# A change to a kernel

A Trainium2 kernel in Tile. Each change is traced through the code before it is run; then its result is given, and at the end why.

## The inputs

From the reference program:

~~~python
D_MODEL = 2048
BATCH = 1
SEQ = 256
DEPTH = 1
MEM_LEN = 256
RMS_EPS = 1e-6
A_HEADS = 12
A_HEAD_DIM = 128
A_WIDTH = A_HEADS * A_HEAD_DIM
MOBA_BLOCK = 256
MOBA_TOPK = 3
MOBA_Q_CHUNK = 32
REL_BUCKETS = 32
REL_MAX_DIST = 128
B_HEAD_DIM = 64
B_WIDTH = 1536
B_HEADS = B_WIDTH // B_HEAD_DIM
DECAY_LORA = max(32, int(round(1.8 * math.sqrt(D_MODEL) / 32)) * 32)
AAA_LORA = DECAY_LORA
LNX_EPS = 64e-5
C_HEADS = 4
C_HEAD_DIM = 256
C_WIDTH = C_HEADS * C_HEAD_DIM
N_BRANCHES = 3
IN_SPLITS = (3 * A_WIDTH, A_WIDTH, 3 * B_WIDTH, B_WIDTH, DECAY_LORA, AAA_LORA, C_WIDTH, C_WIDTH, N_BRANCHES * D_MODEL)
IN_WIDTH = sum(IN_SPLITS)
kernel_name = 'hybrid_moba_rwkv7_mem_block'
_first_inputs = setup_inputs
_narrow_inputs = setup_inputs
~~~

The reference program's inputs, by name, type and shape:

~~~text
x: float32 [1, 256, 2048]
mem: float32 [1, 256, 2048]
rel_bias: float32 [32, 12]
norm_g: float32 [1, 2048]
mem_norm_g: float32 [1, 2048]
w_in: float32 [1, 2048, 20672]
rw_mu_r: float32 [1, 1536]
rw_mu_k: float32 [1, 1536]
rw_mu_v: float32 [1, 1536]
rw_mu_w: float32 [1, 96]
rw_mu_a: float32 [1, 96]
rw_w0: float32 [1, 1536]
rw_w_decay2: float32 [1, 96, 1536]
rw_a0: float32 [1, 1536]
rw_w_aaa2: float32 [1, 96, 1536]
rw_k_k: float32 [1, 1536]
rw_k_a: float32 [1, 1536]
rw_r_k: float32 [1, 24, 64]
rw_lnx_w: float32 [1, 1536]
rw_lnx_b: float32 [1, 1536]
w_mem_kv: float32 [1, 2048, 2048]
w_proj_a: float32 [1, 1536, 2048]
w_proj_b: float32 [1, 1536, 2048]
w_proj_c: float32 [1, 1024, 2048]
w_out: float32 [1, 2048, 2048]
final_norm_g: float32 [2048]
~~~

## The kernel

This version passes the check below.

~~~python
import math
from collections import deque
from contextlib import ExitStack
import numpy as np
import concourse.bass as bass
import concourse.tile as tile
from concourse import mybir
from concourse._compat import with_exitstack
FT = mybir.dt.float32
FR = mybir.dt.float32r
AF = mybir.ActivationFunctionType
OP = mybir.AluOpType
AX = mybir.AxisListType
T = 256
D = 2048
HA = 12
BW = 1536
NG = 6
KC = 4
CW = 256
NEG = -1.0e30
DECAY = -math.exp(-0.5)
def bucket_onehot():
    dist = 255 - np.arange(256)
    nf = np.maximum(dist, 16).astype(np.float32)
    large = 16 + (np.log(nf / np.float32(16)) / np.float32(math.log(8.0)) * np.float32(16)).astype(np.int32)
    b = np.where(dist < 16, dist, np.minimum(large, 31))
    return (np.arange(32)[:, None] == b[None, :]).astype(np.float32)
@with_exitstack
def tile_hybrid(ctx: ExitStack, tc: tile.TileContext, x, mem, rel_bias, norm_g, mem_norm_g, w_in,
                mu_r, mu_k, mu_v, mu_w, mu_a, w0, w_decay2, a0, w_aaa2, k_k, k_a, r_k, lnx_w, lnx_b,
                w_mem_kv, w_proj_a, w_proj_b, w_proj_c, w_out, final_norm_g, onehot, out):
    nc = tc.nc
    pe, act, dve, pool = nc.tensor, nc.scalar, nc.vector, nc.gpsimd
    const = ctx.enter_context(tc.tile_pool(name="const", bufs=1))
    big = ctx.enter_context(tc.tile_pool(name="big", bufs=1))
    wp = ctx.enter_context(tc.tile_pool(name="wp", bufs=1))
    stat = ctx.enter_context(tc.tile_pool(name="stat", bufs=2))
    psum = ctx.enter_context(tc.tile_pool(name="psum", bufs=1, space=bass.MemoryType.PSUM))
    dram = ctx.enter_context(tc.tile_pool(name="dram", bufs=1, space=bass.MemoryType.DRAM))
    ctx.enter_context(tc.manual_schedule())
    def ps_main():
        return psum.tile([128, 512], FT, name="pm", bufs=4)
    def ps_side():
        return psum.tile([128, 512], FT, name="psd", bufs=4)
    hT = big.tile([128, 16, 2, 256], FR, name="hT")
    ya = big.tile([128, 12, 256], FT, name="ya")
    yb = big.tile([128, 12, 256], FT, name="yb")
    p0 = ExitStack()
    xp = p0.enter_context(tc.tile_pool(name="xp", bufs=1))
    x_sb = xp.tile([128, 2, D], FT, name="x_sb")
    xv = x[0].rearrange("(t p) d -> p t d", p=128)
    for h in range(2):
        for t in range(2):
            cs = slice(h * D // 2, (h + 1) * D // 2)
            (nc.scalar if t else nc.sync).dma_start(x_sb[:, t, cs], xv[:, t, cs])
    ident = const.tile([128, 128], FT, name="ident")
    pool.memset(ident, 1.0)
    pool.affine_select(ident, ident, pattern=[[1, 128]], compare_op=OP.is_equal, fill=0.0,
                       base=0, channel_multiplier=-1)
    epsc = const.tile([128, 2], FT, name="epsc")
    pool.memset(epsc[:, 0:1], 1e-6)
    pool.memset(epsc[:, 1:2], 64e-5)
    warm = const.tile([128, 1], FT, name="warm")
    def load_sqrt():
        act.activation(warm, epsc[:, 0:1], AF.Sqrt)
    load_sqrt()
    def flat(ap):
        n = 1
        for s in ap.shape:
            n *= s
        return bass.AP(tensor=ap.tensor, offset=ap.offset, ap=[[128, n // 128], [1, 128]])
    PC = {}
    def load_params(which, tag, eng):
        prow = xp.tile([128, 128], FT, name="prow" + tag)
        if tag == "2":
            pool.memset(prow, 0.0)
        r0 = 0
        for nm, ap, n in which:
            if n:
                eng.dma_start(prow[r0:r0 + n, :], flat(ap))
            else:
                eng.dma_start(prow[r0:r0 + 1, 0:96], ap)
                n = 1
            PC[nm] = (tag, r0)
            r0 += n
        return prow
    par = {}
    def turn_params(prow, tag, n=128):
        p = ps_side()
        pe.transpose(p[:, 0:n], prow[0:n], ident[0:n, 0:n])
        par[tag] = const.tile([128, n], FT, name="par" + tag)
        dve.tensor_copy(par[tag], p[:, 0:n])
    def pcol(nm, i, n=128):
        tag, c = PC[nm]
        return par[tag][0:n, c + i:c + i + 1]
    prow1 = load_params((("g", norm_g, 16),), "1", pool)
    prow2 = load_params((("mur", mu_r, 12), ("muk", mu_k, 12), ("muv", mu_v, 12), ("a0", a0, 12),
                         ("kk", k_k, 12), ("ka", k_a, 12), ("rk", r_k, 12), ("lnb", lnx_b, 12), ("w0", w0, 12), ("mg", mem_norm_g, 16),
                         ("muw", mu_w, 0), ("mua", mu_a, 0)), "2", pool)
    def rsqrt_a(ss, n, scale, eps, tag):
        s = stat.tile([128, n], FT, name="rs_s" + tag)
        act.activation(s, ss, AF.Sqrt, scale=scale, bias=epsc[:, eps:eps + 1])
        v = stat.tile([128, n], FT, name="rs_v" + tag)
        dve.tensor_scalar(v, ss, scale, (1e-6, 64e-5)[eps], op0=OP.mult, op1=OP.add)
        return v, s
    def rsqrt_b(v, s, n, tag):
        r = stat.tile([128, n], FT, name="rs_r" + tag)
        dve.reciprocal(r, s)
        dve.tensor_tensor(s, r, r, OP.mult)
        dve.scalar_tensor_tensor(s, s, -0.5, v, op0=OP.mult, op1=OP.mult)
        dve.scalar_tensor_tensor(r, s, 1.5, r, op0=OP.add, op1=OP.mult)
        return r
    def turned(src, g_nm, dst, k):
        p = ps_side()
        pv = p.rearrange("p (a t c) -> p a t c", a=2, t=2)
        for a in range(2):
            for t in range(2):
                pe.transpose(pv[:, a, t], src[:, t, (k + a) * 128:(k + a + 1) * 128], ident)
        def fin():
            for a in range(2):
                g = pcol(g_nm, k + a)
                act.activation(dst[:, k + a, 0], two(p)[:, a], AF.Copy, scale=g)
            for a in range(2):
                g = pcol(g_nm, k + a)
                dve.scalar_tensor_tensor(dst[:, k + a, 1], two(p)[:, a], g, dst[:, k + a, 0].bitcast(FT),
                                         op0=OP.mult, op1=OP.subtract)
        return fin
    def norm_T(src, g_nm, dst, scr):
        ss = stat.tile([128, 2], FT, name="nt_ss")
        sp = stat.tile([128, 2, 2], FT, name="nt_sp")
        H = D // 2
        for h in range(2):
            for t in range(2):
                q = src[:, t, h * H:(h + 1) * H]
                if t:
                    dve.scalar_tensor_tensor(scr[:, t], q, 1.0, q, op0=OP.mult, op1=OP.mult, accum_out=sp[:, t, h:h + 1])
                else:
                    act.activation(scr[:, t], q, AF.Square, accum_out=sp[:, t, h:h + 1])
            yield 1
        dve.tensor_reduce(ss, sp, AX.X, OP.add)
        v, s = rsqrt_a(ss, 2, 1.0 / D, 0, "n")
        rstd = rsqrt_b(v, s, 2, "n")
        for h in range(2):
            cs = slice(h * H, (h + 1) * H)
            act.activation(src[:, 0, cs], src[:, 0, cs], AF.Copy, scale=rstd[:, 0:1])
            dve.tensor_scalar(src[:, 1, cs], src[:, 1, cs], rstd[:, 1:2], None, op0=OP.mult)
        yield 2
        for k in range(0, 16, 2):
            turned(src, g_nm, dst, k)()
            yield 1
    def split(dst, src):
        act.activation(dst[:, :, 0], src, AF.Copy)
        dve.tensor_tensor(dst[:, :, 1], src, dst[:, :, 0].bitcast(FT), OP.subtract)
    flags = {}
    lanes = []
    clock = [0]
    def add_lane(gen, rest=0):
        lanes.append([clock[0] + rest, gen])
    def later(rest, fn, *a):
        def g():
            fn(*a)
            yield 1
        add_lane(g(), rest)
    def step_lanes():
        clock[0] += 1
        for ln in list(lanes):
            if ln[0] > clock[0]:
                continue
            try:
                d = next(ln[1])
                ln[0] = clock[0] + (d or 1)
            except StopIteration:
                lanes.remove(ln)
    def force(*keys):
        n = 0
        while not all(k in flags for k in keys):
            step_lanes()
            n += 1
            assert n < 3000, (keys, "stuck")
    def drain():
        n = 0
        while lanes:
            step_lanes()
            n += 1
            assert n < 3000, "stuck"
    def wait(*keys):
        while not all(k in flags for k in keys):
            yield 1
    class Job:
        def __init__(self, w, c0, n, kt, a, evac, mode="fm", m=128, before=None, pre=None, add=dve):
            self.w, self.c0, self.n, self.kt, self.a = w, c0, n, kt, a
            self.evac, self.mode, self.m, self.before, self.pre, self.add = evac, mode, m, before, pre, add
    RAWA, SPA = 3, 3
    seq = []
    at = {"dma": 0, "split": 0}
    raws, wts = {}, {}
    def issue_dma():
        i = at["dma"]
        j, c = seq[i]
        r = wp.tile([128, KC, CW], FT, name="raw", bufs=RAWA)
        W = j.w.shape[-1]
        nc.sync.dma_start(r[:, :, 0:j.n], bass.AP(tensor=j.w.tensor, offset=j.w.offset + c * KC * 128 * W + j.c0,
                                                  ap=[[W, 128], [128 * W, KC], [1, j.n]]))
        raws[i] = r
        at["dma"] += 1
    def issue_split(eng=dve, hold=None):
        i = at["split"]
        j, c = seq[i]
        w = wp.tile([128, KC, 2, CW], FR, name="wt", bufs=SPA + 1)
        r = raws.pop(i)
        act.activation(w[:, :, 0, 0:j.n], r[:, :, 0:j.n], AF.Copy)
        def low():
            eng.tensor_tensor(w[:, :, 1, 0:j.n], r[:, :, 0:j.n], w[:, :, 0, 0:j.n].bitcast(FT), OP.subtract)
        if hold is None:
            low()
        else:
            hold.append(low)
        wts[i] = w
        at["split"] += 1
    def prefetch(i, lim):
        while True:
            if at["dma"] < len(seq) and at["dma"] - at["split"] < RAWA:
                issue_dma()
            elif at["split"] < min(at["dma"], i + SPA + 1, lim):
                issue_split()
            else:
                break
    def products(j, ps, f, c, w):
        a = j.a() if callable(j.a) else j.a
        for k in range(KC):
            kt = c * KC + k
            first, last = kt == 0, kt == j.kt - 1
            if j.mode == "fm":
                hi, lo = (w[:, k, x, f * j.m:(f + 1) * j.m] for x in range(2))
                both, top = a[:, kt].rearrange("p x n -> p (x n)"), a[:, kt, 0]
            else:
                hi, lo = (a[:, kt, x, f * 128:(f + 1) * 128] for x in range(2))
                both, top = w[:, k].rearrange("p x n -> p (x n)"), w[:, k, 0]
            if j is seq[-1][0]:
                for n, (l, r) in enumerate(((hi, w[:, k, 0]), (hi, w[:, k, 1]), (lo, w[:, k, 0]))):
                    pe.matmul(ps[:, 0:256], l, r, start=first and n == 0, stop=last and n == 2)
                continue
            pe.matmul(ps[0:j.m], hi, both, start=first, stop=last, skip_group_check=True)
            pe.matmul(ps[0:j.m, 256:512], lo, top, start=False, stop=last, skip_group_check=True)
    def take(j, ps, f):
        if f == 0:
            j.t = wp.tile([128, 2, 256], FT, name="et")
            j.dst, j.done = j.evac(j.t)
        t = j.t[0:j.m, f]
        act.activation(t, ps[0:j.m, 256:512], AF.Copy)
        if j.mode == "out":
            dve.tensor_tensor(j.dst[f], ps[:, 0:256], j.dst[f], OP.add)
            dve.tensor_tensor(j.dst[f], j.dst[f], t, OP.add)
        elif j.add is pool:
            act.activation(j.dst[f], ps[0:j.m, 0:256], AF.Copy)
            pool.tensor_tensor(j.dst[f], j.dst[f], t, OP.add)
        else:
            dve.tensor_tensor(j.dst[f], ps[0:j.m, 0:256], t, OP.add)
        if f == 1:
            j.done()
    kept = []
    def issue_mm(i):
        j, c = seq[i]
        if c == 0:
            if j.before:
                j.before()
            j.ps = [None, None]
        if j.pre:
            j.pre(c)
        end = c == j.kt // KC - 1
        w = wts.pop(i)
        if j is seq[-1][0]:
            kept.append(w)
            if c == 0:
                j.ps[0] = ps_main()
            products(j, j.ps[0], 0, c, w)
            if end:
                out_half(0, j.ps[0])
                ps = ps_main()
                for cc, ww in enumerate(kept):
                    products(j, ps, 1, cc, ww)
                out_half(1, ps)
            return
        for f in range(2):
            if c == 0:
                j.ps[f] = ps_main()
            products(j, j.ps[f], f, c, w)
            if end:
                take(j, j.ps[f], f)
    def two(p):
        return p.rearrange("p (a t) -> p a t", a=2)
    w_in2, wm2 = w_in[0], w_mem_kv[0]
    QA, KA, VA, ZA = 0, 1536, 3072, 4608
    RB, KB, VB, ZB = 6144, 7680, 9216, 10752
    LW, QC, ZC, GT = 12288, 12480, 13504, 14528
    E = {}
    p1 = ExitStack()
    def open_p1():
        nm = [0]
        rw = p1.enter_context(tc.tile_pool(name="rw", bufs=1))
        E["rw"] = rw
        for k, sh in (("GS", [128, 8, 4, 128]), ("XF", [128, 8, 128]), ("X64", [64, 8, 64]),
                      ("S", [128, 2, 128])):
            E[k] = rw.tile(sh, FT, name=k)
        pool.memset(E["GS"][64:128, :, :, 0:64], 0.0)
        for k in ("XF", "X64", "S"):
            pool.memset(E[k], 0.0)
        for k in ("lw", "la"):
            E[k] = rw.tile([96, 256], FT, name=k + "_t")
    msk = const.tile([128, 2, 128], FT, name="msk")
    ones = const.tile([128, 1], FT, name="ones")
    fd = dram.tile([HA, 385], FT, name="fd")
    def consts_lane():
        rb = xp.tile([32, HA], FT, name="rb")
        oh = xp.tile([32, 256], FT, name="oh")
        pool.dma_start(rb, rel_bias)
        pool.dma_start(oh, onehot)
        pool.memset(msk, 1.0)
        pool.affine_select(msk[:, 0], msk[:, 0], pattern=[[1, 128]], compare_op=OP.is_gt, fill=0.0,
                           base=0, channel_multiplier=-1)
        pool.affine_select(msk[:, 1], msk[:, 1], pattern=[[1, 128]], compare_op=OP.is_ge, fill=0.0,
                           base=0, channel_multiplier=-1)
        pool.tensor_copy(msk[64:128, :, 0:64], msk[64:128, :, 64:128])
        pool.memset(ones, 1.0)
        fb = xp.tile([HA, 385], FT, name="fb")
        pool.memset(fb[:, 256:385], NEG)
        yield 1
        turn_params(prow2, "2")
        for nm in ("a0", "w0"):
            c = PC[nm][1]
            dve.tensor_scalar(par["2"][:, c:c + 12], par["2"][:, c:c + 12], 0.5, None, op0=OP.mult)
        p = ps_side()
        pe.matmul(p[0:HA, 0:256], rb, oh, start=True, stop=True)
        dve.tensor_copy(fb[:, 0:256], p[0:HA, 0:256])
        pool.dma_start(fd, fb)
        yield 1
    def shift_lerp(dst, d, mu, done, m=128):
        raw = E["rw"].tile([128, 2, 257], FT, name="lraw")
        pool.memset(raw[0:m, :, 0:1], 0.0)
        def fin():
            for i in range(2):
                dve.scalar_tensor_tensor(dst[i], d[0:m, i], mu[i], raw[0:m, i, 1:257], op0=OP.mult, op1=OP.add)
            done()
        def got():
            pool.tensor_tensor(d[0:m], raw[0:m, :, 0:256], raw[0:m, :, 1:257], OP.subtract)
            later(2, fin)
        return [raw[0:m, i, 1:257] for i in range(2)], got
    def lora_evac(d):
        p0.close()
        open_p1()
        def done():
            act.activation(E["lw"], E["lw"], AF.Tanh)
            flags["lora"] = True
        return shift_lerp([E["lw"], E["la"]], d, [pcol("muw", 0, 96), pcol("mua", 0, 96)], done, m=96)
    St = {}
    def rkv_evac(g, nm, mu):
        def f(d):
            if g:
                force(("rkv_free", g - 1))
            t = E["rw"].tile([128, 2, 256], FT, name=nm)
            St[nm, g] = t
            def done():
                flags[nm, g] = True
            return shift_lerp([t[:, 0], t[:, 1]], d, [pcol(mu, 2 * g), pcol(mu, 2 * g + 1)], done)
        return f
    def silu_evac(g, nm, free):
        def f(t):
            if g:
                force((free, g - 1))
            z = E["rw"].tile([128, 2, 256], FT, name=nm)
            St[nm, g] = z
            def fin():
                dve.tensor_tensor(z, z, t, OP.mult)
                flags[nm, g] = True
            def got():
                later(2, act.activation, t, z, AF.Sigmoid)
                later(3, fin)
            return [z[:, 0], z[:, 1]], got
        return f
    def keep_evac(nm, g):
        def f(_):
            if g:
                force(("attn", g - 1))
            t = E["rw"].tile([128, 2, 256], FT, name=nm)
            St[nm, g] = t
            return [t[:, 0], t[:, 1]], lambda: later(1, lambda: flags.update({(nm, g): True}))
        return f
    def pairs_lane(g):
        rw = E["rw"]
        c0 = g * 256
        yield from wait("lora")
        if g:
            yield from wait(("decay_free", g - 1))
        wd = rw.tile([96, 256], FT, name="wd")
        wa = rw.tile([96, 256], FT, name="wa")
        pool.dma_start(wd, w_decay2[0][:, c0:c0 + 256])
        pool.dma_start(wa, w_aaa2[0][:, c0:c0 + 256])
        yield 3
        p = ps_side()
        sg = rw.tile([128, 2, 256], FT, name="sg")
        for q in range(2):
            pe.matmul(p[:, q * 256:(q + 1) * 256], wd[:, q * 128:(q + 1) * 128], E["lw"], start=True, stop=True)
        for q in range(2):
            act.activation(sg[:, q], p[:, q * 256:(q + 1) * 256], AF.Tanh, scale=0.5, bias=pcol("w0", 2 * g + q))
        yield 1
        dve.tensor_scalar(sg, sg, 0.5, 0.5, op0=OP.mult, op1=OP.add)
        p = ps_side()
        av = rw.tile([128, 2, 256], FT, name="av")
        for q in range(2):
            pe.matmul(p[:, q * 256:(q + 1) * 256], wa[:, q * 128:(q + 1) * 128], E["la"], start=True, stop=True)
        for q in range(2):
            act.activation(av[:, q], p[:, q * 256:(q + 1) * 256], AF.Tanh, scale=0.5,
                           bias=pcol("a0", 2 * g + q))
        ep = rw.tile([128, 2, 2, 129], FT, name="ep")
        en = rw.tile([128, 2, 2, 129], FT, name="en")
        pool.memset(ep[:, :, :, 0:1], 0.0)
        for q in range(2):
            for c in range(2):
                for t in (0, 64):
                    dve.tensor_tensor_scan(ep[:, q, c, 1 + t:65 + t], ones.to_broadcast([128, 64]),
                                           sg[:, q, c * 128 + t:c * 128 + t + 64], 0.0, OP.mult, OP.add)
        yield 2
        mid = rw.tile([128, 2, 2, 1], FT, name="mid")
        dve.tensor_copy(mid, ep[:, :, :, 64:65])
        dve.tensor_scalar(av, av, 0.5, 0.5, op0=OP.mult, op1=OP.add)
        dve.tensor_tensor(ep[:, :, :, 0:65], ep[:, :, :, 0:65], mid.to_broadcast([128, 2, 2, 65]), OP.subtract)
        act.activation(en, ep, AF.Exp, scale=-DECAY)
        act.activation(ep, ep, AF.Exp, scale=DECAY)
        yield 1
        yield from wait(("R", g), ("K", g))
        r, k = St.pop(("R", g)), St.pop(("K", g))
        kk = rw.tile([128, 2, 256], FT, name="kk")
        km = rw.tile([128, 2, 256], FT, name="km")
        for q in range(2):
            pr = 2 * g + q
            dve.tensor_scalar(kk[:, q], k[:, q], pcol("kk", pr), None, op0=OP.mult)
            dve.tensor_scalar(km[:, q], av[:, q], -1.0, pcol("ka", pr), op0=OP.add, op1=OP.mult)
        dve.scalar_tensor_tensor(km, km, 1.0, k, op0=OP.add, op1=OP.mult)
        sq = rw.tile([128, 2, 256], FT, name="sg")
        act.activation(sq, kk, AF.Square)
        AR = rw.tile([128, 2, 2, 2, 128], FT, name="AR", bufs=2)
        tok = rw.tile([128, 2, 4, 128], FT, name="tok", bufs=2)
        nb = rw.tile([128, 2, 2, 2], FT, name="nb", bufs=2)
        bs = rw.tile([128, 2, 2, 2], FT, name="bs", bufs=2)
        esc = rw.tile([128, 2], FT, name="esc", bufs=2)
        def c2(t):
            return t.rearrange("p q (c j) -> p q c j", c=2)
        dve.tensor_tensor(AR[:, :, :, 1], c2(r), ep[:, :, :, 1:129], OP.mult)
        yield 1
        for q in range(2):
            dve.scalar_tensor_tensor(r[:, q], r[:, q], pcol("rk", 2 * g + q), km[:, q], op0=OP.mult, op1=OP.mult)
        dve.tensor_tensor(AR[:, :, :, 0], c2(kk), ep[:, :, :, 0:128], OP.mult)
        dve.tensor_tensor(av, kk, av, OP.mult)
        if g:
            yield from wait(("gram", g - 1))
        yield 1
        BK = rw.tile([128, 2, 2, 320], FT, name="BK")
        dve.tensor_tensor(BK[:, :, :, 0:128], c2(av), en[:, :, :, 1:129], OP.mult)
        dve.tensor_tensor(BK[:, :, :, 192:320], c2(km), en[:, :, :, 1:129], OP.mult)
        act.activation(BK[:, :, :, 128:192], BK[:, :, :, 0:64], AF.Copy)
        dve.tensor_tensor(esc, ep[:, :, 0, 128], en[:, :, 1, 0], OP.mult)
        flags["decay_free", g] = True
        for t, o in ((sq, nb), (r, bs)):
            p = ps_side()
            pv = p.rearrange("p (c q t) -> p c q t", c=2, q=2)
            for c in range(2):
                for q in range(2):
                    pe.transpose(pv[:, c, q], t[:, q, c * 128:(c + 1) * 128], ident)
            dve.tensor_reduce(o.rearrange("p c q h -> p (c q h)"), p.rearrange("p (u v) -> p u v", u=8), AX.X, OP.add)
        dve.tensor_scalar(nb, nb, 1e-24, -1.0, op0=OP.max, op1=OP.mult)
        dve.reciprocal(nb, nb)
        yield 1
        yield from wait(("V", g))
        yield 1
        v = St.pop(("V", g))
        for q in range(2):
            p = ps_side()
            pv = p.rearrange("p (a c) -> p a c", a=4)
            for c in range(2):
                pe.transpose(pv[:, c], v[:, q, c * 128:(c + 1) * 128], ident)
            pe.transpose(pv[:, 2], BK[:, q, 0, 192:320], ident)
            pe.transpose(pv[:, 3], BK[:, q, 0, 0:128], ident)
            act.activation(tok[:, q, 0:3], pv[:, 0:3], AF.Copy)
            for h in range(2):
                dve.tensor_scalar(tok[:, q, 3, 64 * h:64 * h + 64], pv[:, 3, 64 * h:64 * h + 64],
                                  nb[:, 0, q, h:h + 1], None, op0=OP.mult)
        flags["rkv_free", g] = True
        add_lane(rw_lane(g, AR, BK, tok, nb, bs, esc))
        yield 1
    def rw_lane(g, AR, BK, tok, nb, bs, esc):
        LO, HI = slice(0, 64), slice(64, 128)
        rw, GS, XF, X64 = (E[k] for k in ("rw", "GS", "XF", "X64"))
        if g:
            yield from wait(("state_free", g - 1))
        for c in range(2):
            for q in range(2):
                pv = [ps_side()[:, 0:384].rearrange("p (w x t) -> p w x t", w=3, x=2) for h in range(2)]
                for w, k0, cc in ((0, 0, HI), (1, 192, HI), (2, 128, LO)):
                    for h in range(2):
                        rows = slice(64 * h, 64 * h + 64)
                        pe.matmul(pv[h][:, w], BK[rows, q, c, k0:k0 + 128], AR[rows, q, c, :, cc], start=True, stop=True)
                for h in range(2):
                    u = c * 4 + q * 2 + h
                    n = nb[:, c, q, h:h + 1]
                    dve.scalar_tensor_tensor(GS[:, u, 0:2, HI], pv[h][:, 0], n, msk[:, :, HI], op0=OP.mult, op1=OP.mult)
                    dve.tensor_tensor(GS[:, u, 2:4, HI], pv[h][:, 1], msk[:, :, HI], OP.mult)
                    dve.scalar_tensor_tensor(GS[LO, u, 0:2, LO], pv[h][LO, 2], n[LO], msk[LO, :, LO],
                                             op0=OP.mult, op1=OP.mult)
                    dve.tensor_tensor(GS[HI, u, 2:4, LO], pv[h][HI, 2], msk[HI, :, LO], OP.mult)
                yield 1
        flags["gram", g] = True
        S = E["S"]
        halves = [slice(64 * h, 64 * h + 64) for h in range(2)]
        def from_v(c, AY):
            p = ps_side()
            pv = p.rearrange("p (q n) -> p q n", q=2)
            for q in range(2):
                if c:
                    pe.matmul(pv[:, q], S[:, q], AR[:, q, 1].rearrange("p x t -> p (x t)"), start=True, stop=False,
                              skip_group_check=True)
                for h, rows in enumerate(halves):
                    pe.matmul(pv[rows, q], tok[:, q, c, rows],
                              GS[:, c * 4 + 2 * q + h, 2:4].rearrange("p x t -> p (x t)"), start=(c == 0), stop=True,
                              skip_group_check=True)
            act.activation(AY, p.rearrange("p (q x t) -> p q x t", q=2, x=2), AF.Copy)
        def turn_a(AY, W):
            p = ps_side()
            for q in range(2):
                pe.transpose(p[:, q * 128:q * 128 + 128], AY[:, q, 0], ident)
            act.activation(W[:, 0], p[:, 0:256].rearrange("p (i v) -> p i v", i=4), AF.Copy)
        d1 = dram.tile([4, 8, 32, 32], FT, name="d1", bufs=2)
        d2 = dram.tile([32, 8, 4, 32], FT, name="d2", bufs=2)
        D4 = [slice(32 * d, 32 * d + 32) for d in range(4)]
        for d, s in enumerate(D4):
            nc.sync.dma_start(d1[d].rearrange("u s t -> s u t"), GS[s, :, 0, s])
        NB = rw.tile([128, 32, 32], FT, name="NB")
        X = rw.tile([128, 8, 32], FT, name="X")
        tmp = rw.tile([128, 2, 64], FT, name="fs_t")
        pool.memset(X, 0.0)
        for r in range(4):
            pool.memset(X[D4[r]].rearrange("p k c -> p (k c)")[:, r:256:36], 1.0)
        yield 1
        for s in D4:
            nc.sync.dma_start(NB[s], d1.rearrange("d u s t -> (d u) s t"))
        for w in range(2, 4):
            nc.sync.dma_start(GS[LO, :, w, LO], GS[HI, :, w, LO])
        yield 2
        for c in range(31, 0, -1):
            k0 = max(0, (c - 3 + 3) // 4)
            m = 8 - k0
            half = (c // 2, c) if c > 3 else (0, c)
            parts = [half] + ([(0, c // 2)] if c > 3 else [])
            tv = []
            for lo, hi in parts:
                t = tmp[:, len(tv):len(tv) + 1, 0:m * (hi - lo)].rearrange("p o (k n) -> p (o k) n", k=m)
                tv.append(t)
                dve.tensor_tensor(t, X[:, k0:8, c:c + 1].to_broadcast([128, m, hi - lo]),
                                  NB[:, lo:hi, c].rearrange("p (o n) -> p o n", o=1).to_broadcast([128, m, hi - lo]),
                                  OP.mult)
            for t, (lo, hi) in zip(tv, parts):
                dve.tensor_tensor(X[:, k0:8, lo:hi], X[:, k0:8, lo:hi], t, OP.add)
            if c % 5 == 0:
                yield 1
            if c == 25:
                pool.memset(GS[HI, :, 2:4, LO], 0.0)
            if c == 15:
                if g:
                    yield from wait(("pair_free", g - 1))
                AY0 = rw.tile([128, 2, 2, 128], FT, name="AY0", tag="Yq")
                from_v(0, AY0)
            if c == 10:
                W = rw.tile([128, 2, 4, 64], FT, name="W")
                turn_a(AY0, W)
        for r, s in enumerate(D4):
            nc.sync.dma_start(d2[:, :, r], X[s])
        yield 1
        XN = rw.tile([128, 8, 32], FT, name="XN")
        XT = rw.tile([128, 8, 32], FT, name="XT")
        for d, s in enumerate(D4):
            nc.sync.dma_start(XN[s], d2[8 * d:8 * d + 8].rearrange("u k r c -> (k r) u c"))
        yield 3
        dve.transpose(XT, XN)
        yield 1
        for s in D4:
            pool.tensor_copy(XF[s, :, s], XT[s])
        Z = rw.tile([128, 8, 32], FT, name="Z")
        p = ps_side()
        pv = p[:, 0:256].rearrange("p (u s) -> p u s", u=8)
        for b in (0, 64):
            lo, hi = slice(b, b + 32), slice(b + 32, b + 64)
            for u in range(8):
                pe.matmul(pv[hi, u], GS[lo, u, 0, hi], XN[lo, u], start=True, stop=True,
                          tile_position=(b, b + 32))
        for hi in (slice(32, 64), slice(96, 128)):
            act.activation(Z[hi], pv[hi], AF.Copy)
        for s in D4[0:2]:
            act.activation(X64[s, :, s], XN[s], AF.Copy)
        yield 1
        p = ps_side()
        pv = p[:, 0:256].rearrange("p (u s) -> p u s", u=8)
        for b in (0, 64):
            lo, hi = slice(b, b + 32), slice(b + 32, b + 64)
            for u in range(8):
                pe.matmul(pv[lo, u], Z[hi, u], XT[hi, u], start=True, stop=True, tile_position=(b + 32, b))
        for u in range(8):
            pe.matmul(pv[32:64, u], XT[32:64, u], Z[32:64, u], start=True, stop=True, tile_position=(32, 32))
        act.activation(X64[32:64, :, 0:32], pv[32:64], AF.Copy)
        for b in (0, 64):
            act.activation(XF[b:b + 32, :, b + 32:b + 64], pv[b:b + 32], AF.Copy)
        yield 1
        Z2 = rw.tile([128, 8, 64], FT, name="Z2", tag="NB")
        p = ps_side()
        pv = p.rearrange("p (u s) -> p u s", u=8)
        for u in range(8):
            pe.matmul(pv[64:128, u], GS[0:64, u, 0, 64:128], X64[:, u], start=True, stop=True)
        act.activation(Z2[64:128, 0:4], pv[64:128, 0:4], AF.Copy)
        dve.tensor_copy(Z2[64:128, 4:8], pv[64:128, 4:8])
        yield 1
        p = ps_side()
        pv = p.rearrange("p (u s) -> p u s", u=8)
        for u in range(8):
            pe.matmul(pv[0:64, u], Z2[64:128, u], XF[64:128, u, 64:128], start=True, stop=True)
        act.activation(XF[0:64, :, 64:128], pv[0:64], AF.Copy)
        yield 1
        Tt = rw.tile([128, 2, 2, 2, 128], FT, name="Tt", tag="NB")
        AY1, YT = Tt[:, 0], Tt[:, 1]
        for c in range(2):
            AY = (AY0, AY1)[c]
            if c:
                from_v(1, AY)
                yield 1
                W = rw.tile([128, 2, 4, 64], FT, name="W")
                turn_a(AY, W)
                yield 1
            p = ps_side()
            pv = p[:, 0:256].rearrange("p (i v) -> p i v", i=4)
            for i in range(4):
                pe.matmul(pv[:, i], XF[:, c * 4 + i], W[:, 0, i], start=True, stop=True)
            act.activation(W[:, 1], pv, AF.Copy)
            yield 1
            if c == 0:
                p = ps_side()
                pv = p[:, 0:128].rearrange("p (q v) -> p q v", q=2)
                for q in range(2):
                    for h, rows in enumerate(halves):
                        pe.matmul(pv[rows, q], tok[:, q, 2, rows], tok[:, q, 0, rows], start=True, stop=False)
                        pe.matmul(pv[rows, q], tok[:, q, 3, rows], W[:, 1, q * 2 + h], start=False, stop=True)
                for rows in halves:
                    dve.tensor_tensor(S[rows, :, rows], pv[rows],
                                      esc[rows].rearrange("p (q o) -> p q o", o=1).to_broadcast([64, 2, 64]), OP.mult)
            p = ps_side()
            pv = p[:, 0:256].rearrange("p (q t) -> p q t", q=2)
            for q in range(2):
                for h, rows in enumerate(halves):
                    pe.matmul(pv[rows, q], W[:, 1, 2 * q + h], GS[:, c * 4 + 2 * q + h, 1], start=True, stop=True)
            dve.tensor_tensor(YT[:, c], pv, AY[:, :, 1], OP.add)
            yield 1
        flags["state_free", g] = True
        lnw = rw.tile([128, 1, 256], FT, name="lnw")
        pool.dma_start(lnw[:, 0], bass.AP(tensor=lnx_w.tensor, offset=lnx_w.offset + g * 256, ap=[[0, 128], [1, 256]]))
        yield 1
        Y = rw.tile([128, 8, 64], FT, name="Y")
        p = ps_side()
        for c in range(2):
            for q in range(2):
                pe.transpose(p[:, c * 256 + q * 128:c * 256 + q * 128 + 128], YT[:, c, q], ident)
        py = p.rearrange("p (u v) -> p u v", u=8)
        mean = rw.tile([128, 8], FT, name="gn_m")
        dve.tensor_reduce(mean, py, AX.X, OP.add)
        dve.tensor_scalar(mean, mean, 1.0 / 64, None, op0=OP.mult)
        def b64(t):
            return t.rearrange("p (u o) -> p u o", o=1).to_broadcast([128, 8, 64])
        dve.tensor_tensor(Y, py, b64(mean), OP.subtract)
        yield 1
        Yq = rw.tile([128, 8, 64], FT, name="Yq")
        act.activation(Yq, Y, AF.Square)
        yield 1
        var = rw.tile([128, 8], FT, name="gn_v")
        dve.tensor_reduce(var, Yq, AX.X, OP.add)
        sv, ssq = rsqrt_a(var, 8, 1.0 / 64, 1, "g")
        yield 1
        rstd = rsqrt_b(sv, ssq, 8, "g")
        dve.tensor_tensor(Y, Y, b64(rstd), OP.mult)
        Yc = Y.rearrange("p (c x) v -> p c (x v)", c=2)
        pool.tensor_tensor(Yc, Yc, lnw.to_broadcast([128, 2, 256]), OP.mult)
        for c in range(2):
            dve.tensor_tensor(
                Yq[:, c * 4:c * 4 + 4].rearrange("p (q h) v -> p q h v", q=2),
                tok[:, :, c].rearrange("p q (h v) -> p q h v", h=2),
                bs[:, c].rearrange("p q (h o) -> p q h o", o=1).to_broadcast([128, 2, 2, 64]), OP.mult)
        yield 2
        dve.tensor_tensor(Y, Y, Yq, OP.add)
        flags["pair_free", g] = True
        yield 2
        yield from wait(("zsb", g))
        p = ps_side()
        pv = p.rearrange("p (q c t) -> p q c t", q=2, c=2)
        for q in range(2):
            for c in range(2):
                pe.transpose(pv[:, q, c], Y[:, c * 4 + 2 * q:c * 4 + 2 * q + 2].rearrange("p h v -> p (h v)"), ident)
        z = St.pop(("zsb", g))
        for q in range(2):
            dve.scalar_tensor_tensor(yb[:, 2 * g + q], two(p)[:, q], pcol("lnb", 2 * g + q), z[:, q],
                                     op0=OP.add, op1=OP.mult)
        flags["rw", g] = True
        yield 1
    def attn_a(g):
        rw = E["rw"]
        fr = dram.tile([2, 128, 385], FT, name="fr", bufs=2)
        pool.dma_start(fr, bass.AP(tensor=fd.tensor, offset=fd.offset + 2 * g * 385, ap=[[385, 2], [0, 128], [1, 385]]))
        bias = rw.tile([128, 2, 256], FT, name="bias")
        pool.dma_start(bias, bass.AP(tensor=fr.tensor, offset=fr.offset + 127,
                                     ap=[[384, 128], [128 * 385, 2], [1, 256]]))
        yield from wait(("qa", g), ("ka", g))
        q, k = St[("qa", g)], St[("ka", g)]
        p1_, p0_ = ps_side(), ps_side()
        for h in range(2):
            pe.matmul(p1_[:, h * 256:h * 256 + 256], q[:, h, 128:256], k[:, h], start=True, stop=True)
        for h in range(2):
            pe.matmul(p0_[:, h * 128:h * 128 + 128], q[:, h, 0:128], k[:, h, 0:128], start=True, stop=True)
        s = rw.tile([128, 2, 384], FT, name="as")
        sc = 128.0 ** -0.5
        dve.scalar_tensor_tensor(s[:, :, 0:256], two(p1_), sc, bias, op0=OP.mult, op1=OP.add)
        dve.scalar_tensor_tensor(s[:, :, 256:384], two(p0_[:, 0:256]), sc, bias[:, :, 128:256], op0=OP.mult, op1=OP.add)
        mx = rw.tile([128, 2, 2], FT, name="amx", bufs=2)
        sm = rw.tile([128, 2, 2], FT, name="asm", bufs=2)
        parts = ((0, slice(0, 256)), (1, slice(256, 384)))
        for i, sl in parts:
            dve.tensor_reduce(mx[:, i], s[:, :, sl], AX.X, OP.max, negate=True)
        yield 1
        for h in range(2):
            for i, sl in parts:
                act.activation(s[:, h, sl], s[:, h, sl], AF.Exp, bias=mx[:, i, h:h + 1], accum_out=sm[:, i, h:h + 1])
        yield 1
        dve.reciprocal(sm, sm)
        for h in range(2):
            for i, sl in parts:
                dve.tensor_scalar(s[:, h, sl], s[:, h, sl], sm[:, i, h:h + 1], None, op0=OP.mult)
        yield 3
        pT = rw.tile([128, 2, 384], FT, name="pT")
        for h in range(2):
            p = ps_side()
            for i, o in ((0, 256), (1, 0), (2, 128)):
                pe.transpose(p[:, i * 128:i * 128 + 128], s[:, h, o:o + 128], ident)
            act.activation(pT[:, h], p[:, 0:384], AF.Copy)
        yield 1
        yield from wait(("va", g))
        v = St[("va", g)]
        p = ps_side()
        for h in range(2):
            pe.matmul(p[:, h * 256:h * 256 + 256], v[:, 0, h * 128:h * 128 + 128], pT[:, h, 0:256],
                      start=True, stop=False, skip_group_check=True)
            pe.matmul(p[:, h * 256 + 128:h * 256 + 256], v[:, 1, h * 128:h * 128 + 128], pT[:, h, 256:384],
                      start=False, stop=True, skip_group_check=True)
        yield from wait(("zsa", g))
        dve.tensor_tensor(ya[:, 2 * g:2 * g + 2], two(p), St[("zsa", g)], OP.mult)
        flags["attn", g] = True
        yield 1
    norm_r = []
    fins = {}
    consts = []
    held = []
    def x_stats():
        scr = xp.tile([128, 2, D // 2], FT, name="nt_scr")
        sp = stat.tile([128, 2, 3], FT, name="x_sp")
        dve.memset(sp, 0.0)
        def sq(eng, t, c0, n, i):
            q, o, acc = x_sb[:, t, c0:c0 + n], scr[:, int(eng is dve), 0:n], sp[:, t, i:i + 1]
            if eng is dve:
                dve.scalar_tensor_tensor(o, q, 1.0, q, op0=OP.mult, op1=OP.mult, accum_out=acc)
            else:
                act.activation(o, q, AF.Square, accum_out=acc)
        sq(act, 0, 0, 1024, 0)
        sq(dve, 1, 0, 1024, 0)
        sq(act, 0, 1024, 1024, 1)
        turn_params(prow1, "1", 16)
        p = ps_side()
        pe.transpose(p[:, 0:128], x_sb[:, 0, 1024:1152], ident)
        for i in range(18):
            pe.transpose(p[:, 0:128], ident, ident)
        sq(dve, 1, 1024, 512, 1)
        sq(act, 1, 1536, 512, 2)
        ss = stat.tile([128, 2], FT, name="x_ss")
        dve.tensor_reduce(ss, sp, AX.X, OP.add)
        v, s = rsqrt_a(ss, 2, 1.0 / D, 0, "n")
        issue_split(hold=held)
        norm_r.append(rsqrt_b(v, s, 2, "n"))
    def x_quarter(q):
        r, cs = norm_r[0], slice(512 * q, 512 * q + 512)
        act.activation(x_sb[:, 0, cs], x_sb[:, 0, cs], AF.Copy, scale=r[:, 0:1])
        dve.tensor_scalar(x_sb[:, 1, cs], x_sb[:, 1, cs], r[:, 1:2], None, op0=OP.mult)
        fins[q] = [turned(x_sb, "g", hT, 4 * q + 2 * a) for a in range(2)]
    def lora_pre(c):
        if c == 0:
            x_stats()
            x_quarter(0)
            x_quarter(1)
            held.pop()()
        elif c < 3:
            x_quarter(c + 1)
        for f in fins.pop(c):
            f()
        if c == 0:
            issue_split(pool)
            consts.append(consts_lane())
            next(consts[0])
        if c == 3:
            next(consts[0])
            prefetch(3, 6)
    jobs = [Job(w_in2, LW, 192, 16, hT, lora_evac, m=96, pre=lora_pre, add=pool)]
    RJ, AJ = [], []
    for g in range(NG):
        c = g * 256
        RJ += [Job(w_in2, RB + c, 256, 16, hT, rkv_evac(g, "R", "mur"), add=pool, before=(lambda g=g: add_lane(pairs_lane(g)))),
               Job(w_in2, KB + c, 256, 16, hT, rkv_evac(g, "K", "muk"), add=pool),
               Job(w_in2, VB + c, 256, 16, hT, rkv_evac(g, "V", "muv"), add=pool),
               Job(w_in2, ZB + c, 256, 16, hT, silu_evac(g, "zsb", "rw"), add=pool)]
        AJ += [Job(w_in2, QA + c, 256, 16, hT, keep_evac("qa", g), add=pool),
               Job(w_in2, KA + c, 256, 16, hT, keep_evac("ka", g), add=pool, before=(lambda g=g: add_lane(attn_a(g)))),
               Job(w_in2, ZA + c, 256, 16, hT, silu_evac(g, "zsa", "attn"), add=pool),
               Job(w_in2, VA + c, 256, 16, hT, keep_evac("va", g), mode="tm", add=pool)]
    for g in range(NG):
        r, a = RJ[4 * g:4 * g + 4], AJ[3 * g:3 * g + 3]
        jobs += [r[0], r[1], r[2], a[0], a[1], a[2], r[3]]
    jobs += AJ[3 * NG:-2] + [AJ[-1], AJ[-2]]
    p2 = ExitStack()
    def open_p2():
        drain()
        p1.close()
        late = ctx.enter_context(tc.tile_pool(name="late", bufs=1))
        E["ycs"] = late.tile([128, 8, 2, 256], FR, name="ycs")
        cw = p2.enter_context(tc.tile_pool(name="cw", bufs=1))
        E["cw"] = cw
        E["mT"] = cw.tile([128, 16, 2, 256], FR, name="mT")
        E["zc"] = cw.tile([128, 8, 256], FT, name="zc")
        pm = ExitStack()
        mw = pm.enter_context(tc.tile_pool(name="mw", bufs=1))
        m_sb = mw.tile([128, 2, D], FT, name="m_sb")
        scr = mw.tile([128, 2, D // 2], FT, name="m_scr")
        nc.sync.dma_start(m_sb, mem[0].rearrange("(t p) d -> p t d", p=128))
        def mem_lane():
            yield 5
            yield from norm_T(m_sb, "mg", E["mT"], scr)
            flags["mT"] = True
            pm.close()
            E["aw"] = p2.enter_context(tc.tile_pool(name="aw", bufs=1))
        add_lane(mem_lane())
    def c_evac(nm, i, where):
        def f(t):
            def high():
                St[nm, i] = x = E[where].tile([128, 2, 2, 256], FR, name=nm, bufs=2)
                act.activation(x[:, :, 0], t, AF.Copy)
            def low():
                x = St[nm, i]
                dve.tensor_tensor(x[:, :, 1], t, x[:, :, 0].bitcast(FT), OP.subtract)
                flags[nm, i] = True
            def got():
                later(2, high)
                later(3, low)
            return [t[:, 0], t[:, 1]], got
        return f
    def zc_evac(i):
        def f(t):
            z = E["zc"][:, 2 * i:2 * i + 2]
            def fin():
                dve.tensor_tensor(z, z, t, OP.mult)
                flags["zc", i] = True
            def got():
                later(2, act.activation, t, z, AF.Sigmoid)
                later(3, fin)
            return [z[:, 0], z[:, 1]], got
        return f
    def three(o, l, r, first, last):
        for n, (x, y) in enumerate(((0, 0), (0, 1), (1, 0))):
            pe.matmul(o, l(x), r(y), start=first and n == 0, stop=last and n == 2)
    def attn_c(h):
        zc = E["zc"]
        yield from wait(("qc", h), ("kmm", h))
        q, km = St["qc", h], St["kmm", h]
        cw = E["aw"]
        p = ps_side()
        pv = p.rearrange("p (t m) -> p t m", t=2)
        for t in range(2):
            for d in range(2):
                three(pv[:, t], lambda x: q[:, d, x, t * 128:t * 128 + 128], lambda x: km[:, d, x], d == 0, d == 1)
        mx = cw.tile([128, 4], FT, name="cmx", bufs=2)
        s = cw.tile([128, 2, 256], FT, name="cs", bufs=2)
        dve.tensor_reduce(mx[:, 0:2], pv, AX.X, OP.max)
        dve.tensor_scalar(mx[:, 0:2], mx[:, 0:2], -1.0 / 16, None, op0=OP.mult)
        yield 1
        for t in range(2):
            act.activation(s[:, t], pv[:, t], AF.Exp, bias=mx[:, t:t + 1], scale=1.0 / 16,
                           accum_out=mx[:, 2 + t:3 + t])
        yield 1
        dve.reciprocal(mx[:, 2:4], mx[:, 2:4])
        for t in range(2):
            dve.tensor_scalar(s[:, t], s[:, t], mx[:, 2 + t:3 + t], None, op0=OP.mult)
        yield 1
        p = ps_side()
        pv = p.rearrange("p (k t q) -> p k t q", k=2, t=2)
        for k in range(2):
            for t in range(2):
                pe.transpose(pv[:, k, t], s[:, t, k * 128:k * 128 + 128], ident)
        pT = cw.tile([128, 2, 2, 256], FR, name="cpT", bufs=2)
        act.activation(pT[:, :, 0], two(p), AF.Copy)
        dve.tensor_tensor(pT[:, :, 1], two(p), pT[:, :, 0].bitcast(FT), OP.subtract)
        yield 1
        yield from wait(("vmm", h))
        vm = St["vmm", h]
        p = ps_side()
        pv = p.rearrange("p (d q) -> p d q", d=2)
        for d in range(2):
            for k in range(2):
                three(pv[:, d], lambda x: vm[:, k, x, d * 128:d * 128 + 128], lambda x: pT[:, k, x], k == 0, k == 1)
        yt = cw.tile([128, 2, 256], FT, name="yt", bufs=2)
        act.activation(yt, pv, AF.Copy)
        yield from wait(("zc", h))
        yield 1
        dve.tensor_tensor(yt, yt, zc[:, 2 * h:2 * h + 2], OP.mult)
        yield 1
        split(E["ycs"][:, 2 * h:2 * h + 2], yt)
        yield 1
    def start_c():
        force("mT")
        for h in range(4):
            add_lane(attn_c(h))
    qj = [Job(w_in2, QC + 256 * i, 256, 16, hT, c_evac("qc", i, "cw")) for i in range(4)]
    kj = [Job(wm2, 256 * i, 256, 16, lambda: E["mT"], c_evac("kmm", i, "aw")) for i in range(4)]
    vj = [Job(wm2, 1024 + 256 * i, 256, 16, lambda: E["mT"], c_evac("vmm", i, "aw"), mode="tm") for i in range(4)]
    zj = [Job(w_in2, ZC + 256 * i, 256, 16, hT, zc_evac(i)) for i in range(4)]
    zj[0].before, kj[0].before = open_p2, start_c
    jobs += zj[0:3] + [qj[0], kj[0], vj[0], qj[1], kj[1], vj[1], qj[2], kj[2], vj[2], qj[3], kj[3], vj[3], zj[3]]
    s3 = ExitStack()
    def open_p3():
        drain()
        p2.close()
        late2 = ctx.enter_context(tc.tile_pool(name="late2", bufs=1))
        E["late2"] = late2
        E["mg"] = late2.tile([128, 16, 2, 256], FR, name="mg")
        p3 = s3.enter_context(tc.tile_pool(name="p3", bufs=1))
        for nm, n in (("a", 12), ("b", 12)):
            E["y" + nm + "s"] = p3.tile([128, n, 2, 256], FR, name="y" + nm + "s")
        def split_lane():
            for nm, y in (("a", ya), ("b", yb)):
                for i in range(0, 12, 2):
                    split(E["y" + nm + "s"][:, i:i + 2], y[:, i:i + 2])
                    yield 1
                flags["y" + nm + "s"] = True
        add_lane(split_lane())
    gates = {}
    def gate_evac(nm):
        def f(_):
            t = E["late2"].tile([128, 2, 256], FT, name="gt" + nm)
            gates[nm] = t
            return [t[:, 0], t[:, 1]], lambda: later(2, act.activation, t, t, AF.Sigmoid)
        return f
    def proj_evac(nm, c):
        def f(t):
            g = gates[nm]
            def got():
                dve.tensor_tensor(g, t, g, OP.mult)
                if nm == "b":
                    pool.tensor_tensor(g, g, gates["a"], OP.add)
                if nm == "c":
                    m = E["mg"][:, 2 * c:2 * c + 2]
                    gb = gates["b"]
                    later(1, lambda: dve.tensor_tensor(g, g, gb, OP.add))
                    later(2, lambda: act.activation(m[:, :, 0], g, AF.Copy))
                    later(3, lambda: dve.tensor_tensor(m[:, :, 1], g, m[:, :, 0].bitcast(FT), OP.subtract))
            return [t[:, 0], t[:, 1]], got
        return f
    wps = {"a": (w_proj_a[0], 12), "b": (w_proj_b[0], 12), "c": (w_proj_c[0], 8)}
    for c in range(8):
        for i, nm in enumerate("abc"):
            jobs.append(Job(w_in2, GT + i * D + c * 256, 256, 16, hT, gate_evac(nm),
                            before=(open_p3 if c == 0 and i == 0 else None)))
        for nm in "abc":
            w, kt = wps[nm]
            jobs.append(Job(w, c * 256, 256, kt, lambda nm=nm: E["y" + nm + "s"], proj_evac(nm, c),
                            before=((lambda nm=nm: force("y" + nm + "s")) if c == 0 and nm != "c" else None)))
    def open_p4():
        s3.close()
        p4 = ctx.enter_context(tc.tile_pool(name="p4", bufs=1))
        E["p4"] = p4
        load_sqrt()
        E["xo"] = p4.tile([128, 2, D], FT, name="xo")
        E["xg"] = p4.tile([128, 2, D], FT, name="xg")
        E["sso"] = p4.tile([128, 2, 8], FT, name="sso")
        E["gfin"] = p4.tile([128, 1, D], FT, name="gfin")
        nc.sync.dma_start(E["xo"], xv)
        nc.scalar.dma_start(E["gfin"], bass.AP(tensor=final_norm_g.tensor, offset=final_norm_g.offset,
                                               ap=[[0, 128], [1, D]]))
    def by_g(c):
        cs = slice(c * 256, c * 256 + 256)
        pool.tensor_tensor(E["xg"][:, :, cs], E["xo"][:, :, cs],
                           E["gfin"][:, :, cs].to_broadcast([128, 2, 256]), OP.mult)
    def out_evac(c):
        def f(t):
            cs = slice(c * 256, c * 256 + 256)
            xo = E["xo"]
            def squares():
                for f in range(2):
                    act.activation(t[:, f], xo[:, f, cs], AF.Square, accum_out=E["sso"][:, f, c:c + 1])
            def got():
                by_g(c)
                later(2, squares)
            return [xo[:, f, cs] for f in range(2)], got
        return f
    def out_half(t, ps):
        xo, xg = E["xo"], E["xg"]
        cs = slice(1792, 2048)
        s = E["p4"].tile([128, 256], FT, name="osq", bufs=2)
        dve.tensor_tensor(xo[:, t, cs], ps[:, 0:256], xo[:, t, cs], OP.add)
        act.activation(s, xo[:, t, cs], AF.Square, accum_out=E["sso"][:, t, 7:8])
        ss = stat.tile([128, 1], FT, name="o_ss")
        dve.tensor_tensor(xg[:, t, cs], xo[:, t, cs], E["gfin"][:, 0, cs], OP.mult)
        dve.tensor_reduce(ss, E["sso"][:, t], AX.X, OP.add)
        v, s = rsqrt_a(ss, 1, 1.0 / D, 0, "o")
        rstd = rsqrt_b(v, s, 1, "o")
        ov = out[0].rearrange("(t p) d -> p t d", p=128)
        for c0, n, eng in ((0, 512, dve), (512, 512, act), (1024, 512, dve), (1536, 512, dve)):
            cs = slice(c0, c0 + n)
            if eng is act:
                act.activation(xo[:, t, cs], xg[:, t, cs], AF.Copy, scale=rstd)
            else:
                eng.tensor_scalar(xo[:, t, cs], xg[:, t, cs], rstd, None, op0=OP.mult)
            (nc.sync if eng is dve else nc.scalar).dma_start(ov[:, t, cs], xo[:, t, cs])
    wo = w_out[0]
    jobs += [Job(wo, c * 256, 256, 16, lambda: E["mg"], out_evac(c), mode="out", before=(open_p4 if c == 0 else None))
             for c in range(8)]
    for j in jobs:
        for c in range(j.kt // KC):
            seq.append((j, c))
    for _ in range(RAWA):
        issue_dma()
    for i in range(len(seq)):
        if i:
            prefetch(i, i + 1 if i < 4 else len(seq))
        issue_mm(i)
        step_lanes()
_INS = ['x', 'mem', 'rel_bias', 'norm_g', 'mem_norm_g', 'w_in', 'rw_mu_r', 'rw_mu_k', 'rw_mu_v', 'rw_mu_w',
        'rw_mu_a', 'rw_w0', 'rw_w_decay2', 'rw_a0', 'rw_w_aaa2', 'rw_k_k', 'rw_k_a', 'rw_r_k', 'rw_lnx_w',
        'rw_lnx_b', 'w_mem_kv', 'w_proj_a', 'w_proj_b', 'w_proj_c', 'w_out', 'final_norm_g']
_OUTS = [((1, 256, 2048), 'float32')]
def kernel(**inputs):
    import numpy as _np
    import concourse.bacc as _bacc
    import concourse.tile as _tile
    from concourse import mybir as _mybir
    from concourse.bass_utils import run_bass_kernel_spmd as _run
    nc = _bacc.Bacc("TRN2", target_bir_lowering=False, num_devices=1)
    arrays, args = {}, []
    for name in _INS + ['onehot']:
        a = bucket_onehot() if name == 'onehot' else _np.ascontiguousarray(inputs[name])
        arrays[f"in_{name}_dram"] = a
        args.append(nc.dram_tensor(f"in_{name}_dram", a.shape, _mybir.dt.from_np(a.dtype), kind="ExternalInput").ap())
    for i, (shape, dtype) in enumerate(_OUTS):
        dt = _mybir.dt.from_np(_np.dtype(dtype))
        args.append(nc.dram_tensor(f"out_{i}_dram", shape, dt, kind="ExternalOutput").ap())
    with _tile.TileContext(nc) as tc:
        tile_hybrid(tc, *args)
    r = _run(nc, [arrays], core_ids=[0])
    got = tuple(r.results[0][f"out_{i}_dram"] for i in range(len(_OUTS)))
    return got[0]
~~~

## The check

Each version is built for the chip and then run in the instruction-level simulator with its race detector on. The run must end, and the outputs must be finite and agree with the reference within bounds. A version can fail by a data race, a semaphore race, a deadlock, NaN or inf, wrong values, a read of memory that it has not written, or a refusal by the build. The simulator fills memory that was never written with NaN and refuses most reads of bytes that still belong to an earlier tile. Tile gives a tile its slot at its first write; tiles of one tag take their slots in the order in which the code first writes them, while other ready work may be reordered; a deadlock over slots is found when the kernel is built.

## Change 1, to the kernel above

~~~diff
--- before.py
+++ after.py
@@ -311,6 +311,7 @@
     msk = const.tile([128, 2, 128], FT, name="msk")
     ones = const.tile([128, 1], FT, name="ones")
     fd = dram.tile([HA, 385], FT, name="fd")
+    fr = dram.tile([HA, 128, 385], FT, name="fr")
     def consts_lane():
         rb = xp.tile([32, HA], FT, name="rb")
         oh = xp.tile([32, 256], FT, name="oh")
@@ -333,8 +334,12 @@
         p = ps_side()
         pe.matmul(p[0:HA, 0:256], rb, oh, start=True, stop=True)
         dve.tensor_copy(fb[:, 0:256], p[0:HA, 0:256])
-        pool.dma_start(fd, fb)
-        yield 1
+        nc.scalar.dma_start(fd, fb)
+        later(3, spread_rows, 0)
+        yield 1
+    def spread_rows(g):
+        nc.scalar.dma_start(fr[2 * g:2 * g + 2], bass.AP(tensor=fd.tensor, offset=fd.offset + 2 * g * 385,
+                                                         ap=[[385, 2], [0, 128], [1, 385]]))
     def shift_lerp(dst, d, mu, done, m=128):
         raw = E["rw"].tile([128, 2, 257], FT, name="lraw")
         pool.memset(raw[0:m, :, 0:1], 0.0)
@@ -707,10 +712,10 @@
         yield 1
     def attn_a(g):
         rw = E["rw"]
-        fr = dram.tile([2, 128, 385], FT, name="fr", bufs=2)
-        pool.dma_start(fr, bass.AP(tensor=fd.tensor, offset=fd.offset + 2 * g * 385, ap=[[385, 2], [0, 128], [1, 385]]))
+        if g + 1 < NG:
+            later(4, spread_rows, g + 1)
         bias = rw.tile([128, 2, 256], FT, name="bias")
-        pool.dma_start(bias, bass.AP(tensor=fr.tensor, offset=fr.offset + 127,
+        pool.dma_start(bias, bass.AP(tensor=fr.tensor, offset=fr.offset + 2 * g * 128 * 385 + 127,
                                      ap=[[384, 128], [128 * 385, 2], [1, 256]]))
         yield from wait(("qa", g), ("ka", g))
         q, k = St[("qa", g)], St[("ka", g)]
~~~

### Trace

1. The diff, hunk by hunk.
 - Hunk 1 adds one DRAM tile `fr` of shape `[HA, 128, 385]`, tag `fr`, from the `dram` pool (bufs 1), beside `fd`.
 - Hunk 2 moves the `fd` store from the `pool` queue to `nc.scalar`. It queues `later(3, spread_rows, 0)` and defines `spread_rows(g)`, which writes `fr[2g:2g+2]` from `fd` on `nc.scalar`.
 - Hunk 3 removes the per-group `fr` (shape `[2,128,385]`, bufs 2) and its `pool` DMA from `attn_a`. In their place comes `later(4, spread_rows, g + 1)` for g below 5. The `bias` load on `pool` now reads `fr` at offset `2 * g * 128 * 385 + 127`.

2. Names. Does `fr` inside `attn_a` still resolve? No assignment to `fr` remains in `attn_a`, and the only binding in `tile_hybrid` is the new one, made before any lane runs. `FR` is a different name. `spread_rows` is defined after `consts_lane`, but that generator's body first runs in `lora_pre(0)`, called from the final loop. Both names are bound by then.

3. When does `spread_rows(0)` run? `consts_lane` is driven by hand. The first `next(consts[0])` comes in `lora_pre(0)`, and the second in `lora_pre(3)`, which runs inside `issue_mm(3)`. `step_lanes()` follows each `issue_mm`, so `clock[0]` is 3 there. `later(3, ...)` stores 6, and the lane runs at the first step whose clock reaches 6. Without forcing, that is the step after `issue_mm(5)`. A `force` could only bring it earlier, and always after the `fd` store, which was emitted in the line above. So the write of `fd` precedes the read of `fd` in code order.

4. When does `attn_a(0)` first read `fr`? Chunks 0-3 are the lora job; then come R 4-7, K 8-11, V 12-15, qa 16-19 and ka 20-23. `before` of the ka job adds `attn_a(0)` at chunk 20, and it runs at the next step. `spread_rows(0)` was emitted about fifteen steps earlier. The first trip therefore reads written bytes.

5. Middle trips. `attn_a(0)` queues `spread_rows(1)` four clocks after its first step. `AJ` is ordered q, k, z, v per group, so ka of group g has index 4g+1: 1, 5, 9, 13, 17, 21. The six groups take three `AJ` entries each, so ka1 (5) is the last `AJ` entry of the second group, ka2 (9) the first of the fourth, ka3 (13) the second of the fifth and ka4 (17) the last of the sixth. The closest neighbours among these are ka2 and ka3. Between their starts lie the jobs ka2, za2, va2, zsb3, R4, K4, V4 and qa3, that is 32 chunks. Every chunk gives at least one step, so a rest of 4 has passed.

6. Last trip. After ka4 come zsb5, then `AJ[18:-2]` = za4, va4, qa5, ka5. From the start of ka4 to the start of ka5 there are five jobs, or 20 chunks. `spread_rows(5)` is due four clocks after the first step of `attn_a(4)`, well before chunk 20 of that span. For g = 5 the guard `if g + 1 < NG` is 6 < 6, false, so there is no write of rows 12 and 13. The highest slice is `fr[10:12]`, within 12.

7. Could lane bookkeeping delay a spread? `step_lanes` iterates `list(lanes)`, so a lane added during a step begins at a later one. `force` calls `step_lanes` from evacuations, which advances all lanes alike, and `later` waits on no flag. A spread lane thus runs on the exact clock, while the next `attn_a` is not added until its `before`. A `force` only adds steps between the two.

8. Indices of the read. Head block size is 128*385 = 49280. With g = 0 and partition i, the start is 127 + 384i = 385i + (127 - i), the same diagonal inside row i. The last element is 127 + 127*384 + 255 = 49150, below 49280. The second head adds 49280. For g = 5 the base is 10*49280 = 492800, and the last index is 492800 + 49280 + 49150 = 591230, below 12*49280 = 591360. The new base is exactly where `fr[2g]` begins, and all elements read lie in `fr[2g:2g+2]`.

9. Indices of the write. The source `[[385, 2], [0, 128], [1, 385]]` at offset `2 * g * 385` reads heads 2g and 2g+1; for g = 5 it ends at 12*385 = 4620, the size of `fd`. Destination shape is [2,128,385], equal to the source, and each destination element is named once. The repeated name is on the source side only, which the Trainium skill allows in its DMA page.

10. Legality on the new queue. Both moves are fp32 to fp32, with no accumulate and no transpose, so the HWDGE restrictions of the DMA page do not apply. The outer size 2 limits the spread to two engines, with about 128 runs of 1540 bytes each, far below 65,535 descriptors. The `fd` store has 12 rows. No partition step appears in a later SBUF dimension: `fb` is a plain [12,385] tile.

11. Ordering of dependent DMAs. Does moving `fd` and the spread to one queue lose an order? The Trainium skill's DMA page says two DMAs on one queue are not ordered and need a completion semaphore. Tile records the read of `fd` after its write, and the read of `fr` after its write, through the tiles' tensors, and emits those waits. The existing `d1` store and `NB` load on `nc.sync` are the same kind of pair, and `fr` to `bias` now crosses from the ACT queue to the `pool` queue. The hand-built APs keep `fd.tensor` and `fr.tensor`, so the accesses stay attributed to the tiles.

12. Overlap between groups. `spread_rows(g+1)` may run while the `bias` load of g is in flight. Their ranges are [2(g+1)*49280, ...) and at most 2g*49280 + 98430, below (2g+2)*49280. They are disjoint, so no race exists even without a wait. With one tile of that tag no release is awaited.

13. `fb` and `p0.close()`. `fb` lives in `xp`, closed in `lora_evac`, called by `take` after the products of chunk 3. The `fd` store is emitted in `lora_pre(3)`, before that. The release depends on all accessors, the ACT-issued DMA included, so `rw` tiles over those bytes wait for it. The delayed spread touches only `fd` and `fr`, not `xp`.

14. Neighbours on ACT. The `fd` store makes ACT wait for `dve.tensor_copy(fb...)`, which needs the PE product of `rb` and `oh`, loaded by `pool`. All were emitted earlier, and none of them needs a later ACT instruction. For its data the spread waits for the earlier store alone. No cycle forms. On `pool`, `bias` now waits for the ACT-issued write, again emitted before it. SBUF and PSUM allocations are unchanged; in DRAM `fr` takes 12*49280*4 bytes, about 2.4 MB.

15. Weighing. The riskiest new access is the `bias` load of group 5, which depends on a write queued from `attn_a(4)` by clock count rather than by flag. The 20 chunks between ka4 and ka5 against the rest in `later(4, spread_rows, g + 1)` close it. Values are the same as before, as each head's rows hold the same copy of `fd`. No fault was found, so a pass is forecast.

Verdict before the run: it passes the check (chance of passing: 93 in 100).

### Result

The version passed the check. It also gave the right result on a Trainium2 chip.

## Why change 1 passed

A near version produced NaN or inf:

~~~text
NonfiniteError: fr_112 has 65536 nan elements, 100%
~~~

From that version to this one:

~~~diff
--- before.py
+++ after.py
@@ -336,8 +336,9 @@
         dve.tensor_copy(fb[:, 0:256], p[0:HA, 0:256])
         nc.scalar.dma_start(fd, fb)
-        yield 1
-        for h in range(0, HA, 4):
-            pool.dma_start(fr[h:h + 4], bass.AP(tensor=fd.tensor, offset=fd.offset + h * 385,
-                                                ap=[[385, 4], [0, 128], [1, 385]]))
+        later(3, spread_rows, 0)
+        yield 1
+    def spread_rows(g):
+        nc.scalar.dma_start(fr[2 * g:2 * g + 2], bass.AP(tensor=fd.tensor, offset=fd.offset + 2 * g * 385,
+                                                         ap=[[385, 2], [0, 128], [1, 385]]))
     def shift_lerp(dst, d, mu, done, m=128):
         raw = E["rw"].tile([128, 2, 257], FT, name="lraw")
@@ -712,4 +713,6 @@
     def attn_a(g):
         rw = E["rw"]
+        if g + 1 < NG:
+            later(4, spread_rows, g + 1)
         bias = rw.tile([128, 2, 256], FT, name="bias")
         pool.dma_start(bias, bass.AP(tensor=fr.tensor, offset=fr.offset + 2 * g * 128 * 385 + 127,
~~~

The weak point is the first write of `fr`. `consts_lane` is never given to `add_lane`. It is advanced only by `next(consts[0])`, once in `lora_pre(0)` and once in `lora_pre(3)`. The second call stops at the `yield 1` after the `fd` store, and no third call exists, so code behind that yield never emits an instruction.

The near version placed its loop of `pool.dma_start(fr[h:h + 4], ...)` there, so `fr` had no writer. The message `fr_112 has 65536 nan elements, 100%` fits: one `bias` load reads 128 x 2 x 256 = 65536 elements of `fr`, all unwritten, and the simulator fills unwritten memory with NaN. The message names no group; group 0 is likely, as its load is emitted first.

Here `later(3, spread_rows, 0)` stands before that yield and puts the write into `lanes`, which `step_lanes()` does advance. It is due at clock 6, while `attn_a(0)` first runs at clock 21. Each `attn_a(g)` with g below 5 then queues the rows of g + 1, and the next group's load comes at least 20 chunks later. The rule comes from the code: a Python generator emits only up to the last yield it is driven to.

The trace in hindsight. The forecast was right. Step 3 decided it: it saw that `consts_lane` is "driven by hand" with two calls, and that the group 0 write goes through `later`. It did not say that nothing after the second yield runs, which is the near version's fault. Step 15 ranked the group 5 load riskiest; the near run points to the existence of the first write instead.

Step 5 is false in "The closest neighbours among these are ka2 and ka3": ka0 to ka1, ka2 to ka3 and ka3 to ka4 all span 8 jobs, 32 chunks. The margin stands.

Step 11 rested on Tile attributing hand-built APs to their tiles; the race-checked pass is consistent with that, and the correct chip run agrees.

To carry over. When emission code is moved into a generator that is advanced by hand, count the `next` calls against the yields and check that every first write stands before the last yield reached. For writes deferred by a clock, compare the due step with the first read for the first group and for the narrowest gap.
